# A change to a kernel

A Trainium2 kernel in raw Bass. Each change is traced through the code before it is run; then its result is given, and at the end why.

## The inputs

From the reference program:

~~~python
D_MODEL = 1024
BATCH = 1
SEQ = 512
DEPTH = 2
DEC_BATCH = 8
DEC_SEQ = 8
PAST_LEN = 256
PAGE_SIZE = 128
EPS = 1e-6
DN_HEADS = 4
DN_HEAD_DIM = 128
DN_WIDTH = DN_HEADS * DN_HEAD_DIM
CONV_WIDTH = 4
DN_CHUNK = 64
SWA_GROUPS = ((128, 1), (512, 4), (2048, 16))
N_SWA_GROUPS = len(SWA_GROUPS)
SWA_HEADS = 4
SWA_HEAD_DIM = 64
SWA_WIDTH = N_SWA_GROUPS * SWA_HEADS * SWA_HEAD_DIM
SWA_OUT = SWA_HEADS * SWA_HEAD_DIM
SWA_BLOCK = 128
ROPE_THETA = 10000.0
POOL_WINDOWS = (2, 4, 8, 16)
N_POOL_GROUPS = len(POOL_WINDOWS)
POOL_GROUP = 384
POOL_WIDTH = N_POOL_GROUPS * POOL_GROUP
POOL_BUF = max(POOL_WINDOWS) - 1
N_BRANCH = 3
IN_SIZES = (3 * DN_WIDTH, DN_WIDTH, DN_HEADS, DN_HEADS, 3 * SWA_WIDTH, POOL_WIDTH, N_BRANCH * D_MODEL)
IN_COLS = sum(IN_SIZES)
PEER_KEYS = 128
PEER_EXPERTS = PEER_KEYS * PEER_KEYS
PEER_HEADS = 8
PEER_TOPK = 16
PEER_DKEY = 256
PEER_BLOCK = 128
kernel_name = "hybrid_deltanet_dilated_pool_peer_step"
~~~

The reference program's inputs, by name, type and shape:

~~~text
x_prompt: float32 [1, 512, 1024]
x_sample: float32 [8, 8, 1024]
state_delta: float32 [2, 8, 4, 128, 128]
state_conv: float32 [2, 8, 3, 1536]
cache_win0: float32 [2, 8, 128, 2, 4, 64]
cache_win1: float32 [2, 8, 256, 2, 4, 64]
cache_win2: float32 [2, 8, 256, 2, 4, 64]
state_pool: float32 [2, 8, 15, 1536]
norm_mix: float32 [2, 1024]
w_in: float32 [2, 1024, 8968]
conv_w: float32 [2, 4, 1536]
a_log: float32 [2, 4]
dt_bias: float32 [2, 4]
dn_norm: float32 [2, 128]
w_pool: float32 [2, 4, 384, 384]
pool_scale: float32 [2, 1536]
w_branch: float32 [2, 2304, 1024]
w_out: float32 [2, 1024, 1024]
norm_ffn: float32 [2, 1024]
peer_query: float32 [2, 1024, 2048]
peer_subkeys: float32 [2, 2, 128, 128]
peer_up: float32 [2, 16384, 1024]
peer_down: float32 [2, 16384, 1024]
norm_final: float32 [1024]
~~~

## The kernel

This version passes the check below. Parts that the changes do not touch are left out, as marked.

~~~python
import math
import numpy as np
from contextlib import ExitStack
import concourse.bass as bass
from concourse import mybir
F32 = mybir.dt.float32
U32 = mybir.dt.uint32
ALU = mybir.AluOpType
ACT = mybir.ActivationFunctionType
AX = mybir.AxisListType
D = 1024
DEPTH = 2
SEQ, NB, NT = 512, 8, 8
PAST = 256
EPS = 1e-6
H, HD = 4, 128
QKV = 3 * H * HD
CONV = 4
GROUPS = ((128, 1), (512, 4), (2048, 16))
SLOTS, SD = 4, 64
SW = len(GROUPS) * SLOTS * SD
POOLS = (2, 4, 8, 16)
PG = 384
PW = len(POOLS) * PG
PBUF = max(POOLS) - 1
# ... lines 26 to 32 left out
P = 128
TILES = 5
KT = D // P
NS = NB * NT
TOK = SEQ + NS
HALF = TOK // 2
ROWS = [P, P, P, P, NS]
# ... lines 40 to 44 left out
def cols(n):
    return slice(n * P, n * P + ROWS[n])
_at = 0
CONST = {}
# ... lines 49 to 55 stand in the diff
NEG = -1.0e30
def constants():
    c = np.zeros((P, N_CONST), np.float32)
    def put(name, a):
        o, n = CONST[name]
        c[: a.shape[0], o:o + n] = a.reshape(a.shape[0], -1)
# ... lines 62 to 74 left out
    for _, dil in GROUPS[1:]:
# ... lines 76 to 80 left out
    for _, dil in GROUPS[1:]:
        seg.append((PAST + t - np.arange(PAST)[None]) % dil == 0)
    k = np.arange(32)[None]
    for _, dil in GROUPS:
# ... lines 85 to 88 left out
    ang = pos.astype(np.float32).reshape(TILES, P).T[:, :, None] * inv.astype(np.float32)
    put("cos", np.cos(ang))
    put("sin", np.sin(ang))
    cnt = [1.0 / np.minimum(float(w), np.arange(16) + 1.0) for w in POOLS]
# ... lines 93 to 114 stand in the diff
        self.pe_d = make("pe_d")
        self.pe_e = make("pe_e")
        self.act_a = make("act_a")
        self.act_b = make("act_b")
# ... lines 119 to 123 left out
        self.dve_c = make("dve_c")
# ... lines 125 to 178 stand in the diff
        self.delta_stored = keep("delta_stored")
        self.keys_stored = keep("keys_stored")
        self.merge_in = [keep(f"merge_in{i}") for i in range(MERGE_RING)]
        self.gate_weights = [keep(f"gate_weights{i}") for i in range(GATE_RING)]
# ... lines 183 to 188 left out
AT_MIX, AT_LATE, AT_WORK = 0, 8192, 16384
AT_OC = AT_WORK + 16384
class Room:
    def __init__(self, nc, at, end):
        self.nc, self.at, self.end = nc, at, end
    def __call__(self, name, shape, dt=F32):
        at = self.at
# ... lines 196 to 200 left out
class Link:
    def __init__(self, eng, sem):
        self.eng, self.sem, self.n, self.base = eng, sem, 0, 0
# ... lines 204 to 207 left out
def bc(ap, dim, n):
    v = ap.unsqueeze(dim)
    shape = list(v.shape)
    shape[dim] = n
    return v.broadcast_to(shape)
def table(g, name, rows=P):
    o, n = CONST[name]
    return g.consts[0:rows, o:o + n]
def ident(g, rows=P):
    return table(g, "ident", rows)[:, 0:rows]
def layer(ap, l):
# ... lines 219 to 230 stand in the diff
    if True:
        with nc.Block() as block:
            @block.sync
            def _(sp):
                sp.dma_start(gam[:], gamma.broadcast_to([P, D])).then_inc(s.loaded, 16)
                for to, src in sources:
# ... lines 237 to 242 stand in the diff
                act.wait_ge(s.filled, 1)
# ... lines 244 to 252 left out
                if transposed:
                    for u in range(2 * TILES):
                        n, half = u // 2, u % 2
# ... lines 256 to 272 left out
            if transposed:
                @block.tensor
                def _(pe):
                    for u in range(2 * TILES):
                        n, half = u // 2, u % 2
                        pe.wait_ge(s.dve_b, n + 1)
                        if u >= 4:
                            pe.wait_ge(s.act_c, u - 3)
                        for k in range(4):
                            kk = 4 * half + k
# ... lines 283 to 289 stand in the diff
        pe.wait_ge(free_a, u - BANKS_A + 1)
# ... lines 291 to 294 left out
        last = nc.tensor.matmul(part_b(g, u), weights(k), rhs(k)[:, HALF:TOK], start=k == 0, stop=k == nk - 1)
    last.then_inc(done, 1)
# ... lines 297 to 304 left out
def load_slabs(sp, g, ring, sources, ahead=0):
    slab = (g.s.slab0, g.s.slab1)
    for i, src in enumerate(sources):
# ... lines 308 to 313 left out
def slab_ready(eng, g, i, ahead=0):
# ... lines 315 to 322 left out
def delta_stage(nc, g, t, o, l, slab):
    w_in = layer(t["w_in"], l)
    sb = g.space(AT_LATE)
    zT, cc = sb("zT", [P, 4, TOK]), sb("cc", [P, 12, TOK])
# ... lines 327 to 331 left out
    first = inner.above()
# ... lines 333 to 339 stand in the diff
    s = g.s
    wab = sb("wab", [P, KT, 8])
    ext, tail = sb("ext", [P, 12, EXT]), sb("tail", [P, 12, 27])
    vrows, old, new = sb("vrows", [61, P]), sb("old", [24, QKV]), sb("new", [27, QKV])
# ... lines 344 to 346 left out
    with nc.Block() as block:
        @block.sync
        def _(sp):
            load_slabs(sp, g, ring, slabs, ahead=2)
            sp.wait_ge(s.act_d, 1)
            sp.dma_start(layer(o["conv_p"], l).rearrange("b j c -> (b j) c"), new[0:3]).then_inc(s.stored, 16)
            sp.dma_start(layer(o["conv_s"], l).rearrange("b j c -> (b j) c"), new[3:27]).then_inc(s.stored, 16)
            sp.wait_ge(s.stored, 32)
            sp.wait_ge(s.loaded3, 32)
        @block.tensor
        def _(pe):
            for u in range(16):
# ... lines 359 to 380 left out
                if 0 <= c < NORMED:
# ... lines 382 to 387 left out
                    nc.tensor.matmul(g.ps[:, 5, 0:NS], ones[:], sq[:, c % 4, SEQ:TOK], start=True, stop=True).then_inc(s.pe_e, 1)
                if u == 13:
                    pe.wait_ge(s.dve_b, 1)
                    pe.wait_ge(s.dve_d, NORMED)
                    pe.wait_ge(s.ab_read, 1)
                    for c in range(12):
                        last = nc.tensor.transpose(g.ps[0:27, 5 + c // 4, (c % 4) * P:(c % 4 + 1) * P], tail[:, c, :], ident(g))
# ... lines 395 to 400 stand in the diff
        def _(act):
            act.dma_start(vrows[0:48], layer(t["conv_w"], l).rearrange("w (c p) -> (w c) p", p=P)).then_inc(s.loaded, 16)
            act.dma_start(vrows[48:60], layer(t["pool_scale"].rearrange("l (c p) -> l c p", p=P), l)).then_inc(s.loaded, 16)
            act.dma_start(vrows[60:61], t["dn_norm"][bass.ds(l, 1)]).then_inc(s.loaded, 16)
            act.dma_start(old[:], layer(t["state_conv"], l).rearrange("b j c -> (b j) c")).then_inc(s.loaded, 16)
            act.dma_start(wab[:], rows_of(w_in)[:, :, C_AB:C_AB + 8]).then_inc(s.loaded2, 16)
            act.dma_start(heads[:, 0:4], t["a_log"][bass.ds(l, 1)].broadcast_to([P, 4])).then_inc(s.loaded3, 16)
# ... lines 408 to 490 left out
def heads_of(a, n):
    r = ROWS[n]
    return a[0:r, n * 512:n * 512 + H * r].rearrange("p (h c) -> p h c", h=H)
SQ = 4 * 512 + H * NS
DELTA_STORES = 16 * 5
def delta_chunks(nc, g, t, o, l, zT, cc, vecs, ab, heads, gb, sb, slab):
    s = g.s
    krow, vrow = sb("krow", [P, TILES, 512]), sb("vrow", [P, TILES, 512])
    dec, low, lowm, inv, invT, mid = (sb(n, [P, SQ]) for n in ("dec", "low", "lowm", "inv", "invT", "mid"))
    kbg = sb("kbg", [P, TILES, 512])
    st = sb("st", [P, H, NB, HD])
# ... lines 502 to 508 left out
    row = lambda a, n: a[0:ROWS[n], n, :].rearrange("p (h d) -> p h d", h=H)
    bank = lambda b, r, w: g.ps[0:r, b, 0:H * w].rearrange("p (h c) -> p h c", h=H)
# ... lines 511 to 514 left out
    made = lambda unit: units.index(unit) + 1
# ... lines 516 to 519 left out
    turn = lambda unit: units.index(unit) % 2 if units.index(unit) >= wide else 0
# ... lines 521 to 527 left out
    with nc.Block() as block:
# ... lines 529 to 639 left out
        def _(dve):
# ... lines 641 to 691 left out
            for k, step in enumerate(steps):
# ... lines 693 to 695 left out
                for n, j in step:
# ... lines 697 to 702 stand in the diff
                keep = min(GROUPS[i][0], PAST + NT)
                drop = src.shape[1] + NT - keep
                pool.dma_start(dst[:, 0:keep - NT], src[:, drop:]).then_inc(s.stored2, 16)
# ... lines 706 to 713 left out
            for k, step in enumerate(steps):
                for n, j in step:
# ... lines 716 to 720 left out
                    else:
                        pool.wait_ge(s.pe_a, mixed((n, j - 1)))
                    nc.gpsimd.tensor_tensor(heads_of(lowm, n), heads_of(low, n), bc(level(n, j), 1, H), ALU.mult).then_inc(s.masked, 1)
                    if j == 0:
                        pool.wait_ge(s.masked, made((n, 0)))
                        nc.gpsimd.tensor_tensor(heads_of(invT, n), bc(ident(g, ROWS[n]), 1, H), heads_of(lowm, n), ALU.subtract
# ... lines 727 to 739 stand in the diff
    mean = cl[:].rearrange("p n c -> p (n c)")[:, 0:16].rearrange("p (n h) -> p n h", n=4)
    sd_out = layer(o["delta_s"], l)
    z_of = lambda n: zT[:, :, cols(n)]
    out_bank = lambda n: (3, 1)[n % 2]
    with nc.Block() as block:
        @block.sync
        def _(sp):
            for h in range(H):
                sp.dma_start(st[:, h], layer(t["state_delta"], l)[:, h].rearrange("b d e -> d b e")).then_inc(s.loaded, 16)
            sp.dma_start(slab[:], window_slab(t, l, 0)).then_inc(s.win_slab, 16)
            sp.wait_ge(s.dve_b, 4)
            sp.dma_start(layer(o["delta_p"], l)[0].rearrange("h d e -> d h e"), state[:, 0]).then_inc(s.delta_stored, 16)
            for h in range(H):
                sp.wait_ge(s.dve_c, 2 * h + 2)
                sp.dma_start(sd_out[:, h].rearrange("b d e -> d b e"), st[:, h]).then_inc(s.delta_stored, 16)
        @block.tensor
        def _(pe):
# ... lines 757 to 786 left out
            def turns(n):
# ... lines 788 to 791 left out
                    pe.wait_ge(s.act_a, 5)
# ... lines 793 to 822 stand in the diff
                pe.wait_ge(s.dve_d, 3)
# ... lines 824 to 836 stand in the diff
                    if n >= 2:
                        pe.wait_ge(s.u_copied, n - 1)
                    for h in range(H):
                        last = nc.tensor.matmul(g.ps[:, 6 + n % 2, h * P:(h + 1) * P], heads_of(invT, n)[:, h], row(vrow, n)[:, h],
                                                start=True, stop=True)
                    last.then_inc(s.u_sum, 1)
# ... lines 843 to 852 left out
            sample_carried()
# ... lines 854 to 859 stand in the diff
            turns(1)
# ... lines 861 to 869 left out
            for u in range(2, 2 * H):
# ... lines 871 to 890 stand in the diff
            def turned_w(n):
                act.wait_ge(s.summed, n + 1)
                r = ROWS[n]
                nc.scalar.mul(wT[:, n * 512:n * 512 + H * r], g.ps[:, n % 2, 0:H * r], -1.0).then_inc(s.act_a, 1)
# ... lines 895 to 905 left out
                turned_w(n)
# ... lines 907 to 920 stand in the diff
            act.wait_ge(s.dve_e, 1)
            nc.scalar.activation(rn, rn, ACT.Sqrt).then_inc(s.act_d, 1)
        @block.vector
        def _(dve):
            link = Link(dve, s.link_dve)
            def new_values(n):
                dve.wait_ge(s.x_sum, n)
# ... lines 928 to 996 left out
            for u in range(2, 2 * H):
                sample_state(u)
                if u == 3:
                    dve.wait_ge(s.act_d, 1)
                    dve.wait_ge(s.link_dve, link.base + link.n)
# ... lines 1002 to 1008 stand in the diff
class Gates:
    def __init__(self, nc, g, t, l, sb):
        self.nc, self.g, self.l = nc, g, l
        self.w = rows_of(layer(t["w_in"], l))
        self.rows = layer(t["gate_rows"], l)
        self.ring, self.out = sb("gate_ring", [P, GATE_RING, KT, P]), sb("gate_out", [P, GATE_OUT, TOK])
# ... lines 1015 to 1023 left out
    def project(self, pe, v, bank=7, behind=0):
        nc, g, s = self.nc, self.g, self.g.s
        i, at = v // 2, v % 2 * HALF
# ... lines 1027 to 1034 left out
    def copy(self, act, v, bank=7):
        g, s = self.g, self.g.s
        i, at = v // 2, v % 2 * HALF
        if v % 2 == 0 and (self.l or i >= GATE_OUT):
            act.wait_ge(s.gate_stored[i % GATE_OUT], 16 * (self.l * (GATE_UNITS // GATE_OUT) + i // GATE_OUT))
        act.wait_ge(s.gate_sum, self.l * 2 * GATE_UNITS + v + 1)
# ... lines 1041 to 1047 stand in the diff
    late, sb = g.space(AT_LATE), g.space(AT_WORK)
    vals_s, qkT_s = late("vals_s", [P, SW]), late("qkT_s", [P, 12, NS])
    vals = g.space(AT_VALUES)("vals", [P, 4, SW])
    gates = Gates(nc, g, t, l, sb)
# ... lines 1052 to 1066 stand in the diff
    qk = sb("qk", [P, TILES, 2 * SW])
    tmp = sb("tmp", [P, 2, 4 * 24 * 32])
# ... lines 1069 to 1090 stand in the diff
            for i in range(1, 6):
                if i >= 2:
# ... lines 1093 to 1101 stand in the diff
                pool.wait_ge(s.act_b, 3 * TILES + n + 1)
                if n >= 2:
                    pool.wait_ge(s.dve_a, 2 * (n - 1))
                nc.gpsimd.tensor_tensor(work(n, 2), half(n, 1), trig("sin", n), ALU.mult).then_inc(s.pool_a, 1)
                nc.gpsimd.tensor_tensor(work(n, 3), half(n, 1), trig("cos", n), ALU.mult).then_inc(s.pool_a, 1)
# ... lines 1107 to 1146 left out
        def _(act):
            for i in range(6):
                for n in range(TILES):
# ... lines 1150 to 1154 left out
                    else:
                        nc.scalar.copy(dst[:, 0:WB // 2], g.ps[0:NS, u % 4, 0:WB // 2]).then_inc(s.link_act, 1)
                        nc.scalar.copy(dst[:, WB // 2:WB], g.ps[NS:P, u % 4, 0:WB // 2]).then_inc(s.act_b, 1)
                    if i == 5 and n == 0:
                        act.wait_ge(s.delta_stored, DELTA_STORES * (l + 1))
                    for j in range(3 if i == 5 else 0):
                        v = 3 * n + j
# ... lines 1162 to 1169 stand in the diff
            dve.wait_ge(s.delta_stored, DELTA_STORES * (l + 1))
            for n in range(TILES):
                dve.wait_ge(s.act_b, 3 * TILES + n + 1)
                link(nc.vector.tensor_tensor(work(n, 0), half(n, 0), trig("cos", n), ALU.mult))
                link(nc.vector.tensor_tensor(work(n, 1), half(n, 0), trig("sin", n), ALU.mult))
                dve.wait_ge(s.pool_a, 2 * n + 2)
                nc.vector.tensor_tensor(half(n, 0), work(n, 0), work(n, 2), ALU.subtract).then_inc(s.dve_a, 1)
# ... lines 1177 to 1183 stand in the diff
    units = [(n, h) for n in range(4) for h in range(SLOTS)]
    qT = lambda n, i, h: qkT[(h % 2) * SD:(h % 2 + 1) * SD, 2 * i + h // 2, cols(n)]
    kTt = lambda m0, m1, i, h: qkT[(h % 2) * SD:(h % 2 + 1) * SD, 6 + 2 * i + h // 2, m0 * P:m1 * P]
    def segments(n):
        out, at = [], 0
        for i in range(3):
# ... lines 1190 to 1192 left out
            at += w
        return out, at
    mask = table(g, "amask")
# ... lines 1196 to 1205 stand in the diff
        @block.tensor
# ... lines 1207 to 1303 left out
S_CACHED, S_OWN = 5 * P, QUAD * NT
S_WIDTH = S_CACHED + 3 * S_OWN
S_UNITS = [(half, pair) for half in range(2) for pair in range(2)]
# ... lines 1307 to 1310 left out
    def __init__(self, g, t, l, sb):
        self.g, self.t, self.l = g, t, l
        self.keys = sb("kc", [P, KEY_RING, 5, 256])
        self.values = [sb("vc", [P, QUAD, 5, 256]), sb("vc", [P, QUAD, 5, 256])]
# ... lines 1315 to 1327 left out
def window_samples(nc, g, t, l, vals_s, qkT_s, gates, caches, turned, low, high, slots):
# ... lines 1329 to 1338 left out
    key_group = lambda q: kTc[:, 4 * (q % 10):4 * (q % 10) + 4, :]
# ... lines 1340 to 1345 stand in the diff
        def _(sp):
            for b in range(KEY_RING, NB):
                sp.wait_ge(s.pe_a, (10 * (b - KEY_RING) + 9) // 4 + 1)
                caches.load_keys(sp, b, key_rows[b % KEY_RING])
                if b == KEY_RING + 1:
                    caches.load_values(sp, 1, s.loaded2)
            sp.dma_start(pool_slab(slots, 0), pool_weights(t, l, 0)).then_inc(s.pool_slab, 16)
        @block.tensor
        def _(pe):
# ... lines 1355 to 1366 left out
            def scores(u):
                half, pair = S_UNITS[u]
                bank = score_bank(u)
# ... lines 1370 to 1584 left out
def pool_stage(nc, g, t, o, l, oc, slots, merge):
    s = g.s
    sb, high = g.space(AT_WORK), g.space(AT_OC + PW // P * TOK)
# ... lines 1588 to 1591 left out
    new, old = high("new", [PBUF + NS, PW]), high("old", [NB * PBUF, PW])
# ... lines 1593 to 1601 left out
    with nc.Block() as block:
        @block.sync
        def _(sp):
# ... lines 1605 to 1623 left out
            sp.dma_start(pool_p[0], new[0:PBUF]).then_inc(s.stored, 16)
            for b in range(NB):
                sp.dma_start(pool_s[b, PBUF - NT:], new[PBUF + b * NT:PBUF + (b + 1) * NT]).then_inc(s.stored, 16)
# ... lines 1627 to 1632 stand in the diff
                nc.gpsimd.memset(ext[:, i, :, 0:PBUF], 0.0).then_inc(s.filled, 1)
# ... lines 1634 to 1715 left out
            def rows(k):
                gi = group(k)
                act.wait_ge(s.pe_c, k + 1)
                nc.scalar.copy(new[:, gi * PG:(gi + 1) * PG], g.ps[0:PBUF + NS, 7, 0:PG]).then_inc(s.act_c, 1)
# ... lines 1720 to 1738 left out
        def _(dve):
# ... lines 1740 to 1753 left out
            def means(p):
# ... lines 1755 to 1759 left out
                src, other, span = sums[:, p % 2], spare[:, p % 2], 2
                link(nc.vector.tensor_tensor(src[:, 1:UW], e[:, 1:UW], e[:, 0:UW - 1], ALU.add))
                while span < w:
                    link(nc.vector.tensor_tensor(other[:, 2 * span - 1:UW], src[:, 2 * span - 1:UW], src[:, span - 1:UW - span], ALU.add))
                    src, other, span = other, src, 2 * span
# ... lines 1765 to 1776 left out
            for p in range(POOL_UNITS):
                raw(p)
                if p == 0:
                    old_rows(0)
# ... lines 1781 to 1787 stand in the diff
    def __init__(self, g, t, l, slots):
        self.g, self.l, self.slots = g, l, slots
        self.w_b, self.logits = rows_of(layer(t["w_branch"], l)), layer(t["gate_rows"], l)
# ... lines 1791 to 1796 left out
    def load(self, sp, j):
        sem = self.g.s.merge_in[j % MERGE_RING]
# ... lines 1799 to 1803 left out
class Output:
    ORDER = (4, 0, 1, 2, 3)
    def __init__(self, nc, g, t, l, oc, merge, rows, late):
        self.nc, self.g, self.l, self.merge, self.rows, self.late = nc, g, l, merge, rows, late
        self.src = (g.oa, g.ob, oc)
        self.w_o, self.gamma = rows_of(layer(t["w_out"], l)), t["norm_ffn"][bass.ds(l, 1)]
        sb = g.space(AT_WORK)
        self.merged, self.w_out, self.term = sb("merged", [P, KT, TOK]), sb("w_out", [P, KT, D]), sb("term", [P, TOK])
        self.gam, self.junk, self.ss = sb("gam", [P, D]), sb("junk", [P, D]), sb("ss", [P, 8])
        self.columns = [(j, b) for j in range(KT) for b in range(3)]
        self.units = len(self.columns)
# ... lines 1815 to 1818 left out
    def bank(self, n, i):
        return 7 if n == 4 else 4 + 2 * (n % 2) + i
# ... lines 1821 to 1926 left out
    def __init__(self, room):
        self.places = room[:].rearrange("p (i d) -> p i d", i=LATE)
        parts, at = [], 0
        for shape in ((KT, TOK), (3, KT, P), (2, P), (2, P)):
            n = math.prod(shape)
            names = "abc"[:len(shape)]
            sizes = dict(zip(names, shape))
            parts.append(room[:, at:at + n].rearrange(f"p ({' '.join(names)}) -> p {' '.join(names)}", **sizes))
            at += n
        self.hT, self.ring, self.keys, self.keysT = parts
class Router:
    def __init__(self, nc, g, sb, sc, sc0, ids, gates):
        self.nc, self.g, self.sc, self.sc0, self.ids, self.gates = nc, g, sc, sc0, ids, gates
        self.top, self.at = sb("top", [P, 2, TOPK]), sb("at", [P, 2, TOPK], U32)
        self.atf, self.best = sb("atf", [P, 2, TOPK]), sb("best", [P, TOPK])
        self.pos, self.two = sb("pos", [P, TOPK], U32), sb("two", [P, 2, TOPK], U32)
        self.twof, self.num, self.den = sb("twof", [P, 2, TOPK]), sb("num", [P, 2, TOPK]), sb("den", [P, 2, 2])
        self.cand, self.pick = sb("cand", [P, TOPK * TOPK]), sb("pick", [P, 2, TOPK, TOPK])
# ... lines 1945 to 1995 left out
CHOICES = PH * TOPK
# ... lines 1997 to 2016 left out
def score_expert_stage(nc, g, t, l, rows, sc, sc0, ids, gates, router, late, w_q, out, sb):
# ... lines 2018 to 2039 left out
    with nc.Block() as block:
        @block.sync
        def _(sp):
# ... lines 2043 to 2046 left out
            for u in range(NQ):
                if u >= Q_RING:
                    sp.wait_ge(s.pe_a, asked(u - Q_RING))
                sp.dma_start(late.ring[:, u % Q_RING], w_q(u)).then_inc(unit_ring[u % Q_RING], 16)
            sp.wait_ge(s.normed, 1)
            sp.dma_start(rows[NS:P, 4, :], rows[0:NS, 4, :]).then_inc(s.doubled, 16)
            sp.wait_ge(s.gate_ready, len(HEADS))
            sp.wait_ge(s.routed, len(HEADS))
            sp.dma_start(ids[NS:P, 4, 0:CHOICES // 2], ids[0:NS, 4, CHOICES // 2:]).then_inc(s.doubled, 16)
# ... lines 2056 to 2061 stand in the diff
                elif n < TILES - 1 and c0 % TOPK == 0:
                    pool.wait_ge(s.routed, HEADS.index((n, c0 // TOPK)) + 1)
                for k in range(GROUP):
                    q, c = i * GROUP + k, c0 + k
                    if q == EXTENDED:
                        pool.wait_ge(s.pe_b, NQ)
# ... lines 2068 to 2170 left out
        def _(pe):
# ... lines 2172 to 2220 left out
            for i, (n, c0) in enumerate(BY_GROUP):
# ... lines 2222 to 2234 left out
                for k in range(GROUP):
                    q = i * GROUP + k
                    pe.wait_ge(s.diagonal, q + 1)
# ... lines 2238 to 2240 left out
                    ins.then_inc(s.downs_done, 1)
# ... lines 2242 to 2266 stand in the diff
        g.before = sb("before", [P, 1])
        floor, top = nc.sbuf_base, nc.sbuf_top
        floor = -(-floor // 32) * 32
        g.space = lambda at: Room(nc, floor + 4 * at, top)
        g.ps = ctx.enter_context(nc.psum_tensor("ps", [P, 8, 512], F32))
        with nc.Block() as block:
            @block.sync
            def _(sp):
                sp.dma_start(g.consts[:], t["consts"]).then_inc(s.loaded, 16)
                sp.dma_start(g.x[:, 0:4, :], t["x_prompt"][0].rearrange("(n p) d -> p n d", p=P)).then_inc(s.loaded, 16)
                sp.dma_start(g.x[0:NS, 4, :], t["x_sample"].rearrange("b t d -> (b t) d")).then_inc(s.loaded, 16)
                sp.wait_ge(s.loaded, 48)
            @block.gpsimd
            def _(pool):
# ... lines 2281 to 2287 stand in the diff
            g.oa, g.ob = mix("oa", [P, H, TOK]), mix("ob", [P, 2, TOK])
            slab = g.space(AT_SLAB)("slab", [P, KT, WB])
# ... lines 2290 to 2296 left out
            rows, ids, gates = ffn("rows", [P, TILES, D]), ffn("ids", [P, TILES, CHOICES], U32), ffn("gates", [P, TILES, CHOICES])
# ... lines 2298 to 2303 left out
        with ExitStack() as last:
            rows = g.space(AT_LATE)("rows", [P, TILES, D])
# ... lines 2306 to 2308 left out
                def _(sp):
                    sp.dma_start(o["y_p"][0].rearrange("(n p) d -> p n d", p=P), rows[:, 0:4, :]).then_inc(s.stored, 16)
                    sp.dma_start(o["y_s"].rearrange("b t d -> (b t) d"), rows[0:NS, 4, :]).then_inc(s.stored, 16)
                    sp.wait_ge(s.stored, 32)
# ... lines 2313 to 2317 left out
    rows = min(GROUPS[i][0], SEQ if prompt else PAST + NT)
# ... lines 2319 to 2338 left out
~~~

## The check

Each version is built for the chip and then run in the instruction-level simulator with its race detector on. The run must end, and the outputs must be finite and agree with the reference within bounds. A version can fail by a data race, a semaphore race, a deadlock, NaN or inf, wrong values, a read of memory that it has not written, or a refusal by the build. The simulator fills memory that was never written with NaN and refuses most reads of bytes that still belong to an earlier tile.

## Change 1, to the kernel above

~~~diff
--- before.py
+++ after.py
@@ -49,7 +49,7 @@
 for _name, _n in (("ident", P), ("upper_p", P), ("upper_s", P), ("cap_p", P), ("cap_s", P),
                   ("full_s", P), ("levels", LEVELS * P), ("amask", 256 + 512 + 512), ("smask", 736),
                   ("cos", TILES * 32), ("sin", TILES * 32), ("count", len(POOLS) * 16), ("iota", TOPK),
-                  ("own", NB), ("ident2", NS)):
+                  ("own", NB), ("ident2", NS), ("select", 2 * NS)):
     CONST[_name] = (_at, _n)
     _at += _n
 N_CONST = _at
@@ -93,22 +93,23 @@
     put("count", np.tile(np.stack(cnt)[None], (P, 1, 1)))
     put("iota", np.tile(np.arange(TOPK, dtype=np.float32), (P, 1)))
     put("ident2", i[:, None] % NS == np.arange(NS)[None])
+    token = np.arange(NS)
+    first = 32 * (token % 32 // NT) + token % NT
+    put("select", np.stack([(i[:, None] == first + 24 * a) & (token // 32 == a) for a in range(2)], 1) * 1.0)
     put("own", (i[:, None] // NT == np.arange(NB)[None]) * 1.0)
     return c
 class Semaphores:
-    def __init__(self, make, keep):
+    def __init__(self, make, keep, mixing, experts):
         self.loaded = make("loaded")
         self.loaded2 = make("loaded2")
         self.loaded3 = make("loaded3")
         self.map0 = make("map0")
-        self.map1 = make("map1")
         self.slab0 = make("slab0")
         self.slab1 = make("slab1")
         self.slab_free = make("slab_free")
         self.stored = make("stored")
         self.link_act = make("link_act")
         self.link_dve = make("link_dve")
-        self.link_pool = make("link_pool")
         self.pe_a = make("pe_a")
         self.pe_b = make("pe_b")
         self.pe_c = make("pe_c")
@@ -125,54 +126,52 @@
         self.dve_d = make("dve_d")
         self.dve_e = make("dve_e")
         self.pool_a = make("pool_a")
-        self.pool_b = make("pool_b")
-        self.pool_c = make("pool_c")
-        self.pool_d = make("pool_d")
         self.filled = make("filled")
         self.copied = make("copied")
-        self.numbers = make("numbers")
-        self.paced = make("paced")
-        self.dots_done = make("dots_done")
-        self.downs_done = make("downs_done")
-        self.gelus = make("gelus")
-        self.weighted = make("weighted")
-        self.diagonal = make("diagonal")
         self.summed = make("summed")
-        self.x_copied = make("x_copied")
-        self.gate_in = make("gate_in")
-        self.gate_exp = make("gate_exp")
-        self.gate_ready = make("gate_ready")
-        self.routed = make("routed")
-        self.scored = make("scored")
-        self.doubled = make("doubled")
-        self.values_stored = keep("values_stored")
-        self.gcum = make("gcum")
-        self.masked = make("masked")
-        self.started = make("started")
-        self.inv_sum = make("inv_sum")
-        self.inv_done = make("inv_done")
-        self.u_sum = make("u_sum")
-        self.u_copied = make("u_copied")
-        self.x_sum = make("x_sum")
         self.squared = make("squared")
-        self.w_out_in = make("w_out_in")
-        self.branch_sum = make("branch_sum")
-        self.branch_read = make("branch_read")
-        self.gate_open = make("gate_open")
-        self.merged_done = make("merged_done")
-        self.out_sum = make("out_sum")
-        self.x_added = make("x_added")
-        self.hT_a = make("hT_a")
-        self.hT_b = make("hT_b")
-        self.scored0 = make("scored0")
         self.mean_in = make("mean_in")
         self.rooted = make("rooted")
         self.normed = make("normed")
         self.turned = make("turned")
         self.out_done = make("out_done")
-        self.st_scaled = make("st_scaled")
-        self.ab_read = make("ab_read")
-        self.banks_read = make("banks_read")
+        self.dots_done = experts("dots_done")
+        self.downs_done = experts("downs_done")
+        self.gelus = experts("gelus")
+        self.weighted = experts("weighted")
+        self.diagonal = experts("diagonal")
+        self.x_copied = experts("x_copied")
+        self.gate_in = experts("gate_in")
+        self.gate_exp = experts("gate_exp")
+        self.gate_ready = experts("gate_ready")
+        self.routed = experts("routed")
+        self.scored = experts("scored")
+        self.doubled = experts("doubled")
+        self.w_out_in = experts("w_out_in")
+        self.branch_sum = experts("branch_sum")
+        self.branch_read = experts("branch_read")
+        self.gate_open = experts("gate_open")
+        self.merged_done = experts("merged_done")
+        self.out_sum = experts("out_sum")
+        self.x_added = experts("x_added")
+        self.hT_a = experts("hT_a")
+        self.hT_b = experts("hT_b")
+        self.scored0 = experts("scored0")
+        self.gcum = mixing("gcum")
+        self.masked = mixing("masked")
+        self.started = mixing("started")
+        self.inv_sum = mixing("inv_sum")
+        self.inv_done = mixing("inv_done")
+        self.u_sum = mixing("u_sum")
+        self.u_copied = mixing("u_copied")
+        self.x_sum = mixing("x_sum")
+        self.st_scaled = mixing("st_scaled")
+        self.ab_read = mixing("ab_read")
+        self.banks_read = mixing("banks_read")
+        self.pool_b = mixing("pool_b")
+        self.map1 = mixing("map1")
+        self.paced = mixing("paced")
+        self.values_stored = keep("values_stored")
         self.stored2 = keep("stored2")
         self.pool_slab = keep("pool_slab")
         self.win_slab = keep("win_slab")
@@ -219,12 +218,15 @@
     names = " ".join(f"d{i}" for i in range(len(ap.shape) - 1))
     first = names.split(" ")[0]
     return ap[bass.ds(l, 1)].rearrange(f"a {names} -> (a {first}) {names[len(first) + 1:]}")
-def clear_semaphores(nc, g):
-    with nc.Block() as block:
-        @block.gpsimd
-        def _(pool):
-            for first, last in g.runs:
-                pool.sem_clear(range(first, last + 1))
+def next_semaphores(g):
+    g.turn = 1 - g.turn
+    g.s = g.sets[g.turn]
+def clear_other_set(pool, g):
+    for first, last in g.runs[1 - g.turn]:
+        pool.sem_clear(range(first, last + 1))
+def clear_single(pool, runs):
+    for first, last in runs:
+        pool.sem_clear(range(first, last + 1))
 def norm_stage(nc, g, gamma, rows, sb, transposed=True, sources=()):
     s = g.s
     gam, junk, ss = sb("gam", [P, D]), sb("junk", [P, D]), sb("ss", [P, 8])
@@ -237,6 +239,10 @@
                     sp.dma_start(to, src).then_inc(s.loaded3, 16)
                 if sources:
                     sp.wait_ge(s.loaded3, 16 * len(sources))
+            @block.gpsimd
+            def _(pool):
+                clear_other_set(pool, g)
+                clear_single(pool, g.experts_runs)
             @block.scalar
             def _(act):
                 link = Link(act, s.link_act)
@@ -283,7 +289,7 @@
                             last = nc.tensor.transpose(g.ps[:, u % 4, k * P:k * P + ROWS[n]],
                                                        rows[0:ROWS[n], n, kk * P:(kk + 1) * P], ident(g, ROWS[n]))
                         last.then_inc(s.pe_a, 1)
-    clear_semaphores(nc, g)
+    next_semaphores(g)
 BANKS_A, BANKS_B = 3, 2
 def project(nc, g, pe, u, weights, rhs, nk, done, free_a, free_b):
     if u >= BANKS_A:
@@ -333,7 +339,7 @@
     norm_stage(nc, g, t["norm_mix"][bass.ds(l, 1)], first("rows", [P, TILES, D]), first,
                sources=[(slab_view(ring, i, KT, 512), slabs[i]) for i in range(2)])
     delta_in(nc, g, t, o, l, w_in, zT, cc, vecs, ab, heads, ring, slabs, inner)
-    clear_semaphores(nc, g)
+    next_semaphores(g)
     delta_chunks(nc, g, t, o, l, zT, cc, vecs, ab, heads, gb, chunks, slab)
 NORMED = 2 * H
 def delta_in(nc, g, t, o, l, w_in, zT, cc, vecs, ab, heads, ring, slabs, sb):
@@ -395,6 +401,7 @@
                     last.then_inc(s.pe_d, 1)
         @block.gpsimd
         def _(pool):
+            clear_other_set(pool, g)
             nc.gpsimd.memset(ext[:, :, 0:CONV - 1], 0.0).then_inc(s.filled, 1)
             nc.gpsimd.memset(ab[:], 0.0).then_inc(s.filled, 1)
         @block.scalar
@@ -697,6 +704,7 @@
                     update(n, j)
         @block.gpsimd
         def _(pool):
+            clear_other_set(pool, g)
             heads2 = lambda ap: ap.rearrange("b t v h d -> b t v (h d)")
             for i in range(3):
                 src, dst = heads2(layer(t[f"cache_win{i}"], l)), heads2(layer(o[f"win{i}_s"], l))
@@ -727,13 +735,16 @@
                                                 ).then_inc(s.started, 1)
                 if 0 <= k - 3 < TILES:
                     scale_rows(k - 3)
-    clear_semaphores(nc, g)
+    next_semaphores(g)
     state = low[:, 0:1024].rearrange("p (i h e) -> p i h e", i=2, h=H)
     vnew = low[:, 1024:2048].rearrange("p (i h e) -> p i h e", i=2, h=H)
-    ws = low[:, 2048:2048 + H * NS].rearrange("p (h c) -> p h c", h=H)
+    carried_rows, query_rows = vrow[:, 0:2], vrow[:, 2:4]
+    select = table(g, "select").rearrange("p (a c) -> p a c", a=2)
+    window = lambda half, c: slice((half * 4 + c) * NT - 24 * half, (half * 4 + c) * NT - 24 * half + 32)
+    sample_bank = (5, 7)
     u_rows = inv[:, 0:2048].rearrange("p (n h e) -> p n h e", n=4, h=H)
     sample_new = kbg[0:NS, 4].rearrange("p (h e) -> p h e", h=H)
-    kdm = lowm[0:NS, 0:2048].rearrange("p (i b d) -> p i b d", i=2, b=NB)
+    spread_new = lowm[0:NS, 0:2048].rearrange("p (h b e) -> p h b e", h=H, b=4)
     rows_out = kbg[:, 0:2]
     sq, rn, junk = kbg[:, 2, 0:H * NS], kbg[:, 3, 0:H * NS], kbg[:, 3, H * NS:H * NS + HD]
     wT = mid
@@ -793,30 +804,36 @@
                 for h in range(H):
                     last = nc.tensor.transpose(g.ps[:, 0, h * P:(h + 1) * P], rows_out[:, n % 2, h * HD:(h + 1) * HD], ident(g))
                 last.then_inc(s.turned, 1)
+            def sample_rows(of):
+                for half in range(2):
+                    for h in range(H):
+                        for c in range(4):
+                            last = nc.tensor.matmul(g.ps[32 * c:32 * c + 32, sample_bank[half], h * P:(h + 1) * P], of(h)[:, window(half, c)],
+                                                    st[:, h, 4 * half + c], start=True, stop=True)
+                last.then_inc(s.pe_b, 1)
             def sample_carried():
                 pe.wait_ge(s.loaded, 64)
                 pe.wait_ge(s.act_a, 5)
+                pe.wait_ge(s.u_copied, 4)
+                sample_rows(lambda h: wT[:, 2048 + h * NS:2048 + (h + 1) * NS])
+            def sample_queries():
+                pe.wait_ge(s.act_b, 2)
+                sample_rows(lambda h: cc[:, h, SEQ:TOK])
+            def sample_values():
+                for half in range(2):
+                    nc.tensor.matmul(g.ps[0:NS, 6, :], select[:, half], carried_rows[:, half], start=half == 0, stop=False)
                 for h in range(H):
-                    for b in range(NB):
-                        c = h * NS + b * NT
-                        last = nc.tensor.matmul(g.ps[:, 5, c:c + NT], st[:, h, b], wT[:, 2048 + c:2048 + c + NT], start=True, stop=True)
-                last.then_inc(s.pe_b, 1)
-            def sample_values():
-                pe.wait_ge(s.act_b, 1)
-                pe.wait_ge(s.u_copied, 3)
-                for h in range(H):
-                    nc.tensor.matmul(g.ps[0:NS, 6, h * P:(h + 1) * P], heads_of(invT, 4)[:, h], row(vrow, 4)[:, h], start=True, stop=False)
-                    last = nc.tensor.matmul(g.ps[0:NS, 6, h * P:(h + 1) * P], ws[:, h], ident(g), start=False, stop=True)
+                    last = nc.tensor.matmul(g.ps[0:NS, 6, h * P:(h + 1) * P], heads_of(invT, 4)[:, h], row(vrow, 4)[:, h], start=False,
+                                            stop=h == H - 1)
                 last.then_inc(s.pe_b, 1)
             def sample_outputs():
-                pe.wait_ge(s.act_b, 2)
-                pe.wait_ge(s.u_copied, 4)
+                pe.wait_ge(s.act_b, 5)
                 for h in range(H):
                     c = h * NS
                     nc.tensor.matmul(g.ps[:, 7, c:c + NS], sample_new[:, h], heads_of(dec, 4)[:, h], start=True, stop=False)
-                    for b in range(NB):
-                        last = nc.tensor.matmul(g.ps[:, 7, c + b * NT:c + (b + 1) * NT], st[:, h, b], cc[:, h, SEQ + b * NT:SEQ + (b + 1) * NT],
-                                                start=False, stop=b == NB - 1)
+                    for half in range(2):
+                        last = nc.tensor.matmul(g.ps[:, 7, c:c + NS], query_rows[:, half, h * P:(h + 1) * P], select[:, half],
+                                                start=False, stop=half == 1)
                 last.then_inc(s.pe_b, 1)
             def sample_squares():
                 pe.wait_ge(s.act_c, 1)
@@ -824,13 +841,12 @@
                 nc.tensor.matmul(g.ps[:, 2, 0:H * NS], g.ones[:], sq, start=True, stop=True).then_inc(s.pe_e, 1)
             def sample_states(u):
                 h, half = u // 2, u % 2
-                pe.wait_ge(s.pool_a, h + 1)
+                own = slice(32 * half, 32 * half + 32)
+                pe.wait_ge(s.pool_a, half + 1)
                 if u >= 2:
                     pe.wait_ge(s.dve_c, u - 1)
-                for b in range(4):
-                    last = nc.tensor.matmul(g.ps[:, 5 + half, b * P:(b + 1) * P], kdm[:, h % 2, 4 * half + b], sample_new[:, h],
-                                            start=True, stop=True)
-                last.then_inc(s.pe_a, 1)
+                nc.tensor.matmul(g.ps[:, 5 + half, :], krow[own, 4, h * HD:(h + 1) * HD], spread_new[own, h].rearrange("p b e -> p (b e)"),
+                                 start=True, stop=True).then_inc(s.pe_a, 1)
             for n in range(TILES):
                 r = ROWS[n]
                 if n < 4:
@@ -854,6 +870,7 @@
             outputs(1)
             turns(0)
             carried(2)
+            sample_queries()
             sample_values()
             states(2)
             outputs(2)
@@ -871,20 +888,27 @@
                 sample_states(u)
         @block.gpsimd
         def _(pool):
-            def spread(h):
-                nc.gpsimd.tensor_tensor(kdm[:, h % 2], bc(row(krow, 4)[:, h], 1, NB), bc(table(g, "own", NS), 2, HD), ALU.mult
+            clear_other_set(pool, g)
+            def spread(half):
+                own = slice(32 * half, 32 * half + 32)
+                belongs = table(g, "own", NS)[own, 4 * half:4 * half + 4]
+                new = sample_new[own].unsqueeze(2).broadcast_to([32, H, 4, HD])
+                nc.gpsimd.tensor_tensor(spread_new[own], new, belongs.unsqueeze(1).unsqueeze(3).broadcast_to([32, H, 4, HD]), ALU.mult
                                         ).then_inc(s.pool_a, 1)
             def decayed(h):
                 k = 16 + h * NB
                 nc.gpsimd.tensor_tensor(st[:, h], st[:, h], bc(lastg[:, k:k + NB], 2, HD), ALU.mult).then_inc(s.st_scaled, 1)
+            pool.wait_ge(s.pe_b, 2)
+            decayed(0)
+            decayed(1)
+            pool.wait_ge(s.act_b, 5)
+            pool.wait_ge(s.st_scaled, 2)
             spread(0)
+            pool.wait_ge(s.pool_a, 1)
             spread(1)
-            pool.wait_ge(s.pe_b, 3)
-            for h in range(H):
-                decayed(h)
-                if h + 2 < H:
-                    pool.wait_ge(s.pe_a, 2 * h + 2)
-                    spread(h + 2)
+            pool.wait_ge(s.pool_a, 2)
+            decayed(2)
+            decayed(3)
         @block.scalar
         def _(act):
             link = Link(act, s.link_act)
@@ -907,14 +931,18 @@
             squares(0)
             roots(0)
             act.wait_ge(s.pe_b, 1)
-            nc.scalar.copy(ws, bank(5, P, NS)).then_inc(s.act_b, 1)
+            for half in range(2):
+                nc.scalar.copy(carried_rows[:, half], g.ps[:, sample_bank[half], :]).then_inc(s.act_b, 1)
             squares(1)
             roots(1)
             act.wait_ge(s.pe_b, 2)
+            for half in range(2):
+                nc.scalar.copy(query_rows[:, half], g.ps[:, sample_bank[half], :]).then_inc(s.act_b, 1)
+            act.wait_ge(s.pe_b, 3)
             nc.scalar.copy(sample_new, bank(6, NS, HD)).then_inc(s.act_b, 1)
             squares(2)
             roots(2)
-            act.wait_ge(s.pe_b, 3)
+            act.wait_ge(s.pe_b, 4)
             nc.scalar.activation(sq, g.ps[:, 7, 0:H * NS], ACT.Square).then_inc(s.act_c, 1)
             squares(3)
             roots(3)
@@ -1002,7 +1030,7 @@
                     nc.vector.scalar_tensor_tensor(out=g.oa[:, :, cols(4)], in0=g.oa[:, :, cols(4)], scalar=vecs[:, 60:61],
                                                    in1=rn.rearrange("p (h c) -> p h c", h=H), op0=ALU.mult, op1=ALU.mult
                                                    ).then_inc(s.out_done, 1)
-    clear_semaphores(nc, g)
+    next_semaphores(g)
 GATE_UNITS = 3 * KT
 GATE_RING = 3
 GATE_OUT = 2
@@ -1041,7 +1069,7 @@
         self.nc.scalar.copy(self.out[:, i % GATE_OUT, at:at + HALF], g.ps[:, bank, 0:HALF]).then_inc(s.gate_copied, 1)
 AT_VALUES, AT_SLAB = AT_LATE + 1536, AT_LATE + 4608
 AT_CACHES = AT_WORK + 10368
-AT_PROMPT = AT_WORK + 22168
+AT_PROMPT = AT_WORK + 22000
 def window_slab(t, l, i):
     return rows_of(layer(t["w_in"], l))[:, :, C_B + i * WB:C_B + (i + 1) * WB]
 def window_stage(nc, g, t, o, l, slots, slab):
@@ -1052,15 +1080,27 @@
     turned = sb.above()
     qkT = sb("qkT", [P, 12, SEQ])
     window_in(nc, g, t, o, l, slab, vals, vals_s, qkT, qkT_s, gates, sb.above())
-    clear_semaphores(nc, g)
+    next_semaphores(g)
     places = g.space(AT_CACHES)
     caches = Caches(g, t, l, places)
-    window_prompt(nc, g, l, vals, qkT, gates, caches, g.space(AT_PROMPT))
-    clear_semaphores(nc, g)
+    window_prompt(nc, g, o, l, vals, vals_s, qkT, gates, caches, g.space(AT_PROMPT))
+    next_semaphores(g)
     window_samples(nc, g, t, l, vals_s, qkT_s, gates, caches, turned, g.space(AT_VALUES), places, slots)
-    clear_semaphores(nc, g)
+    next_semaphores(g)
 WB = 384
 VALUE_STORES = 16 * 12
+def store_rows(eng, o, l, kv, rows, done):
+    heads2 = lambda ap: ap.rearrange("b t v h d -> b t v (h d)")
+    count = 0
+    for i in range(3):
+        for n in range(3 if i == 0 else 0, 4):
+            at = n * P if i else 0
+            eng.dma_start(heads2(layer(o[f"win{i}_p"], l))[0, at:at + P, kv], rows(n, i)).then_inc(done, 16)
+            count += 16
+        keep = min(GROUPS[i][0], PAST + NT)
+        eng.dma_start(heads2(layer(o[f"win{i}_s"], l))[:, keep - NT:keep, kv], rows(4, i)).then_inc(done, 16)
+        count += 16
+    assert count == VALUE_STORES
 def window_in(nc, g, t, o, l, slab, vals, vals_s, qkT, qkT_s, gates, sb):
     s = g.s
     ring = (slab, sb("ring", [P, KT, WB]))
@@ -1069,22 +1109,8 @@
     half = lambda n, i: qk[0:ROWS[n], n, :].rearrange("p (h a d) -> p h a d", h=24, a=2)[:, :, i]
     trig = lambda name, n: bc(table(g, name, ROWS[n])[:, n * 32:(n + 1) * 32], 1, 24)
     work = lambda n, i: tmp[0:ROWS[n], n % 2, i * 768:(i + 1) * 768].rearrange("p (h d) -> p h d", h=24)
-    heads2 = lambda ap: ap.rearrange("b t v h d -> b t v (h d)")
     value = lambda n: vals[:, n] if n < 4 else vals_s[0:NS]
     turned = lambda n: qkT[:, :, cols(n)] if n < 4 else qkT_s
-    def store_rows(eng, kv, done):
-        count = 0
-        for i in range(3):
-            src = lambda n: (qk[0:ROWS[n], n, SW + i * 256:SW + (i + 1) * 256], value(n)[:, i * 256:(i + 1) * 256])[kv]
-            for n in range(3 if i == 0 else 0, 4):
-                at = n * P if i else 0
-                eng.dma_start(heads2(layer(o[f"win{i}_p"], l))[0, at:at + P, kv], src(n)).then_inc(done, 16)
-                count += 16
-            keep = min(GROUPS[i][0], PAST + NT)
-            eng.dma_start(heads2(layer(o[f"win{i}_s"], l))[:, keep - NT:keep, kv], src(4)).then_inc(done, 16)
-            count += 16
-        assert count == VALUE_STORES
-        return count
     with nc.Block() as block:
         @block.sync
         def _(sp):
@@ -1093,9 +1119,10 @@
                     sp.wait_ge(s.slab_free, i - 1)
                 sp.dma_start(ring[i % 2][:], window_slab(t, l, i)).then_inc((s.slab0, s.slab1)[i % 2], 16)
             sp.wait_ge(s.dve_a, 2 * TILES)
-            store_rows(sp, 0, s.keys_stored)
+            store_rows(sp, o, l, 0, lambda n, i: qk[0:ROWS[n], n, SW + i * 256:SW + (i + 1) * 256], s.keys_stored)
         @block.gpsimd
         def _(pool):
+            clear_other_set(pool, g)
             pool.wait_ge(s.delta_stored, DELTA_STORES * (l + 1))
             for n in range(TILES):
                 r = ROWS[n]
@@ -1162,8 +1189,6 @@
                         act.wait_ge(s.pe_b, v + 1)
                         nc.scalar.copy(turned(n)[:, 4 * j:4 * j + 4, :],
                                        g.ps[:, 4 + v % 4, :].rearrange("p (k c) -> p k c", k=4)[:, :, 0:ROWS[n]]).then_inc(s.act_c, 1)
-            act.wait_ge(s.act_b, 6 * TILES)
-            store_rows(act, 1, s.values_stored)
         @block.vector
         def _(dve):
             link = Link(dve, s.link_dve)
@@ -1177,7 +1202,7 @@
                 nc.vector.tensor_tensor(half(n, 1), work(n, 1), work(n, 3), ALU.add).then_inc(s.dve_a, 1)
 SEG = (0, 256, 768, 1280)
 LEN_S = (128, 256, 256)
-def window_prompt(nc, g, l, vals, qkT, gates, caches, sb):
+def window_prompt(nc, g, o, l, vals, vals_s, qkT, gates, caches, sb):
     s = g.s
     sc, pT = sb("sc", [P, 2, 1280]), sb("pT", [P, 2, 10, P])
     stat = sb("stat", [P, 2, 4])
@@ -1196,10 +1221,13 @@
     with nc.Block() as block:
         @block.sync
         def _(sp):
+            store_rows(sp, o, l, 1, lambda n, i: (vals[:, n] if n < 4 else vals_s[0:NS])[:, i * 256:(i + 1) * 256], s.values_stored)
             sp.wait_ge(s.keys_stored, (l + 1) * VALUE_STORES)
             caches.ahead(sp)
         @block.gpsimd
         def _(pool):
+            clear_other_set(pool, g)
+            clear_single(pool, g.mixing_runs)
             for i in range(len(units)):
                 gates.store(pool, i)
             pool.wait_ge(s.values_stored, (l + 1) * VALUE_STORES)
@@ -1340,6 +1368,7 @@
     with nc.Block() as block:
         @block.gpsimd
         def _(pool):
+            clear_other_set(pool, g)
             for i in range(first_gate // 2, GATE_UNITS):
                 gates.store(pool, i)
         @block.sync
@@ -1627,6 +1656,7 @@
             sp.wait_ge(s.stored, 16 * (2 + NB))
         @block.gpsimd
         def _(pool):
+            clear_other_set(pool, g)
             for i in range(GATE_OUT):
                 pool.wait_ge(s.gate_stored[i], 16 * (l + 1) * (GATE_UNITS // GATE_OUT))
             for i in range(2):
@@ -1781,7 +1811,7 @@
                 means(p)
                 if p % 3 == 2 and p + 1 < POOL_UNITS:
                     old_rows(p // 3 + 1)
-    clear_semaphores(nc, g)
+    next_semaphores(g)
 BRANCHES = ((4, 0), (2, 4), (12, 6))
 MERGE_RING = 3
 class Merge:
@@ -2056,6 +2086,7 @@
             sp.dma_start(gates[NS:P, 4, 0:CHOICES // 2], gates[0:NS, 4, CHOICES // 2:]).then_inc(s.doubled, 16)
         @block.gpsimd
         def _(pool):
+            clear_other_set(pool, g)
             for i, (n, c0) in enumerate(BY_GROUP):
                 if n == TILES - 1 and c0 == 0:
                     pool.wait_ge(s.doubled, 48)
@@ -2242,25 +2273,40 @@
                 if i == TILE_END[n]:
                     pe.wait_ge(s.downs_done, (i + 1) * GROUP)
                     pe.sem_inc(s.summed, 1)
-    clear_semaphores(nc, g)
+    next_semaphores(g)
 def build(nc, t, o):
     with ExitStack() as ctx:
         g = State()
         sb = lambda name, shape, dt=F32: ctx.enter_context(nc.sbuf_tensor(fresh(name), shape, dt))
         numbers = []
-        def keep(name):
-            return ctx.enter_context(nc.semaphore(name))
-        def make(name):
-            sem = keep(name)
-            numbers.append(sem.num)
-            return sem
-        g.s = Semaphores(make, keep)
-        numbers.sort()
-        g.runs, first = [], numbers[0]
-        for a, b in zip(numbers, numbers[1:] + [None]):
-            if b != a + 1:
-                g.runs.append((first, a))
-                first = b
+        def common():
+            made, numbers = {}, []
+            def once(name):
+                if name not in made:
+                    made[name] = ctx.enter_context(nc.semaphore(name))
+                    numbers.append(made[name].num)
+                return made[name]
+            return once, numbers
+        def runs_of(numbers):
+            numbers, runs = sorted(numbers), []
+            first = numbers[0]
+            for a, b in zip(numbers, numbers[1:] + [None]):
+                if b != a + 1:
+                    runs.append((first, a))
+                    first = b
+            return runs
+        (keep, _), (mixing, of_mixing), (experts, of_experts) = common(), common(), common()
+        def one_set(suffix):
+            numbers = []
+            def make(name):
+                sem = ctx.enter_context(nc.semaphore(name + suffix))
+                numbers.append(sem.num)
+                return sem
+            return Semaphores(make, keep, mixing, experts), runs_of(numbers)
+        pairs = [one_set("_0"), one_set("_1")]
+        g.sets, g.runs, g.turn = [made for made, _ in pairs], [runs for _, runs in pairs], 0
+        g.mixing_runs, g.experts_runs = runs_of(of_mixing), runs_of(of_experts)
+        g.s = g.sets[0]
         s = g.s
         g.consts, g.ones = sb("consts_sb", [P, N_CONST]), sb("ones", [P, P])
         g.x, g.pscale = sb("x", [P, TILES, D]), sb("pscale", [P, PW // P])
@@ -2281,7 +2327,7 @@
                 nc.gpsimd.memset(g.ones[:], 1.0).then_inc(s.filled, 1)
                 nc.gpsimd.memset(g.before[:], 0.0).then_inc(s.filled, 1)
                 pool.wait_ge(s.filled, 2)
-        clear_semaphores(nc, g)
+        next_semaphores(g)
         for l in range(DEPTH):
             mix = g.space(AT_MIX)
             g.hT = mix("hT", [P, KT, TOK])
~~~

### Trace

1. The hunks, in order.
- A constant `select` of 2*NS = 128 columns, and its fill.
- `Semaphores` takes `mixing` and `experts`; some names vanish (`link_pool`, `pool_c`, `pool_d`, `numbers`), others become single.
- `clear_semaphores`, a block of its own, becomes `next_semaphores` (flip of set) plus `clear_other_set` on gpsimd in each following block but that of the final stores; `clear_single` sits in norm_stage (experts) and window_prompt (mixing).
- Delta's second block: `carried_rows`, `query_rows` in `vrow`; `spread_new` in `lowm`; banks 5 and 7; 32-row matmuls; `select` matmuls.
- Pool: `spread(half)`, `decayed` reordered. Act: four bank copies.
- `AT_PROMPT` falls by 168 words.
- Value stores move from act in window_in to sync in window_prompt.
- `build` makes two sets.

2. `select`. For token 0..63, first = 32*(token%32//8) + token%8, and row first+24a of column (a, token) is 1 where token//32 == a. Window (half, c) starts at 8(4*half+c) - 24*half: half 0 gives 0, 8, 16, 24 with 32 columns, to 56; half 1 gives 8, 16, 24, 32, to 64. Sample b = 4+c has its columns at 32+8c, which is offset 24 within the window 8+8c. Row 32c+24+t matches first+24 for half 1. For half 0 the offset is 0. Both halves agree, and every window stays within 64.
The shape: the stack on axis 1 gives [P,2,NS]; `put` flattens it to 128 columns. The comparison `token // 32 == a` broadcasts [64] against [128,64]. Name `i` is used as i[:, None] in the neighbouring line, so it holds P rows. Sound.

3. `sample_rows`: output partitions 32c..32c+31, bank 5 or 7, h*128 columns; lhsT [128,32], rhs `st[:, h, b]` [128,128]. Each is its own group with start and stop; different quadrants and columns, no open group is cut, since every matmul completes at once. Clearing bits does not clear data. All 128 partitions of `carried_rows` are thus written, in both halves and all four heads.

4. `sample_values`: bank 6, rows 0..63. The first matmul starts at 512 columns; the second, half 1, accumulates; then each head accumulates on its 128 columns with stop on the last. One start clears the region once, so additions hold. Operand K = 128 for select and `carried_rows`; K=64 for `heads_of(invT,4)` and `row(vrow,4)`. Meaning: wT is -W, so ws = -W S, added to U. As before, ws was added through the identity. Correct.
`sample_outputs`: per h, start on sample_new, then two accumulations of query rows [128 token-rows, 128 e] against select [128,64], giving [e, token]. Good. The Square reads bank 7 at columns 0..255 after pe_b 4.

5. Where is bank 7 otherwise used? U matmuls use bank 6 + n%2 for n<4, so n=1 and n=3 use 7. `sample_carried` is called after the unit loop; it waits u_copied 4, so all four U sums were read out of banks 6 and 7. Was u_copied made by four increments for n=0..3? `if n >= 2: wait n-1` fits one increment per n, and the old sample_outputs waited 4. Fine. Who else reads `vrow` 0..3? The U matmuls do; u_copied 4 follows act or another engine's copy after them, so overwriting by act after pe_b 1, which follows them on the PE, is ordered.

6. Queries rewrite banks 5 and 7 only after act_b 2, the two copies. `sample_outputs` waits act_b 5: two carried, two queries, one sample_new. It rewrites bank 7 after query copies. pe_b is 1 carried, 2 queries, 3 values, 4 outputs; act's waits 1, 2, 3, 4 match. On the PE, carried comes before sample_queries, sample_queries after `carried(2)`; act copies after `roots(0)`, before `squares(1)`. Does `carried(2)` need act past squares(1)? The act copy of carried needs only pe_b 1; queries need act_b 2. Act then squares(1) needs outputs(1)'s product, already issued. Act waits pe_b 2, issued before states(2) on the PE. `sample_values` no longer waits for act_b 1, but needs `carried_rows`: the sample_queries wait of act_b 2 on the same PE queue covers it. Bank 6's earlier U reader is covered by u_copied 4.

7. Can bank 6 in `sample_values` collide with other PE writes or readers such as `sample_states` at bank 5+half = 6? Those come later; sample_states(0) waits pool_a 1, which follows act_b 5, the copy of bank 6. Bank 5 for half 0: the query copy is act_b 3, before 5. sample_states(1) writes bank 6 after act_b 5. Closed.

8. Pool order: after pe_b 2, decayed(0), (1) scale st; both reads of st by the PE (carried and queries) lie at pe_b 1 and 2. Good: outputs no longer read st. Then spread after act_b 5. pool_a 1, 2 for halves; u=0 waits 1, u=1 waits 2, u=2 waits 1. The PE has no further need of pool before. st_scaled counts: 1..4 in head order; the extra `wait st_scaled 2` is met. The dve waiter of st_scaled for h=2 comes after sample_states; DVE's wait on u=2 must not block pool: pool waits only itself after act_b 5. `sample_states(u>=2)` waits dve_c u-1, dve in turn needs pe_a and st_scaled h+1. No ring.

9. `spread_new` is in `lowm`[0:64, 0:2048]: h*512 + b*128 + e. Rows 32*half..+32 multiply `sample_new` by own columns 4*half..+4: row t//8 = b, so exact. Its inputs start in partition 0 or 32, alike. The state matmul: K=32 at partitions 32*half, lhsT krow rows [32,128], rhs [32,512], output bank 5+half, 512 columns. krow row 4 must be the decay-scaled keys as kdm used; same tensor. Bank layout b*P, same as before. The row tiles 0 and 32 write banks 5 and 6 apart, so no shared bank. Successive row tile matmuls in other banks are separate.
`lowm` size SQ = 2304, fits. Who else uses lowm in this block? The printed names use low, inv, kbg, mid; left-out lines may, but kdm lay on the same bytes.

10. Removed `ws` in low 2048.. frees bytes only. `vrow` readers of old values in this block: `row(vrow,n)` for n=0..3 in U and `row(vrow, 4)` in `sample_values`, as printed; `carried_rows` and `query_rows` leave row 4 alone, and u_rows in inv take over. Closed as far as shown.

11. Semaphore sets. In block k on set A, pool clears set B at its start. B was used in block k-1, whose Block end joins all engines; nobody uses B in block k. The next block uses B, cleared before the join. Each `next_semaphores` but the last, ahead of the final stores, needs one clear in the block after: norm_stage, delta_in, two delta blocks, window_in, prompt, samples, pool_stage, score_expert: all have it. Does the delta second block's clear touch set used in chunks? Yes, the other one. The initial block uses set 0, then set 1 in norm. Norm clears set 0. Per layer flips: norm, delta_in, chunks, second, window_in, prompt, samples, pool, score = 9; the sets alternate steadily anyway, even for the final norm.

12. Is `g.s` taken before a flip and used after? In `delta_chunks`, `s = g.s` is at the top, and the second block, after `next_semaphores(g)` in the same function, uses `s.loaded`, `s.pe_b`, `s.act_a` with no printed `s = g.s` anew. The diff adds none: after the flip come `state = ...`, `vnew`, `carried_rows`, down to `mean`, `sd_out`, `z_of`, `out_bank`, all printed contiguous, then `with nc.Block()`.

13. So does the second block count on the old set? Yes: first-block values remain in it, for example pe_a, act_a after chunks. The second block's pool runs `clear_other_set(pool, g)`. But it is evaluated when the block body is traced, with g.turn flipped, so it clears `g.runs[1 - g.turn]`, which is the set of the closure `s`. The second block thus waits on semaphores still holding the first block's values while pool clears the very same ones. `sp.dma_start(st...).then_inc(s.loaded, 16)` and `sp.wait_ge(s.dve_b, 4)` run unordered with that clear.

14. Could `s` be rebound out of sight? Lines 502-508, 511-514 and 516-527 precede the flip; after it, diff context lines 738 onward are shown through `mean = cl`. A second function boundary would be a `def`; none appears, since names `low`, `kbg`, `vrow` are shared. But is the first block's wait on turned_w, `act.wait_ge(s.summed, n+1)`, in the second block? The U sums `s.u_sum` and `turned_w` are in the second block; `pe.wait_ge(s.act_a, 5)` needs five fresh increments. `s` is never rebound in the function's printed lines.

15. Forecast weighing. In the second block every ordinary semaphore is stale and concurrently cleared by pool: `act.wait_ge(s.summed, n + 1)` against a clear that nothing orders. That is certain at build order, and the race detector meets it first; lost increments could also hang the run. Stale passes may also read unfinished banks, but the unordered clear comes first. The single `mixing` semaphores such as u_sum are an additional suspect, as they are no longer cleared between the two delta blocks, though their use looks confined to one block. A semaphore race is the forecast.

Verdict before the run: it fails with a semaphore race (chance of passing: 14 in 100).

### Result

The version failed with a semaphore race.

~~~text
SemaphoreRace: SP (I-2237) increments semaphore 199:loaded_1 from 0 to 16 but is not ordered after Pool (I-2504), which cleared it: on hardware the increment may land before that and be discarded.
~~~

## Trying a fix

Steps 12 and 13 found it: `loaded_1` (199) is the stale `s.loaded` of the second block in `delta_chunks`; SP's I-2237 is an increment from the `st` loads, Pool's I-2504 the clear. The repair must rebind `s` after that flip.

~~~diff
--- before.py
+++ after.py
@@ -737,4 +737,5 @@
                     scale_rows(k - 3)
     next_semaphores(g)
+    s = g.s
     state = low[:, 0:1024].rearrange("p (i h e) -> p i h e", i=2, h=H)
     vnew = low[:, 1024:2048].rearrange("p (i h e) -> p i h e", i=2, h=H)
~~~

The second block then counts on set 0, cleared in the first, while Pool clears set 1, which it no longer uses. In `build`, `s` stays set 0 for the final stores, which is the cleared set there because the flips come out even. The risk is a hidden fault behind this one: left-out waits on `act_b` or `pe_b`, or a `mixing` or `experts` semaphore reused before its clear. Passing is more likely than not. Chance of passing: 77 in 100.

The patched version passed the check.

The run confirms the rebinding: it cures the fault, adds no order and gives up nothing. No left-out wait failed this check; the patched version was not run on a chip. "counts on set 0" holds in the first layer; nine flips a layer swap the sets in the second. That even count assumes a left-out final `norm_stage`.

## Why change 1 failed

A semaphore clear must be ordered against the increments of every block that counts on that set. Here the clears run inside the next block, and no printed line makes all its other engines wait for them first, so they are safe only for a set which that block leaves idle. The old `clear_semaphores` was a block of its own, over before the next began, and with one set a local `s` kept across it did no harm. A chip could discard the increment, and `pe.wait_ge(s.loaded, 64)` might never be met (not run).

The trace in hindsight. The forecast was right. Steps 12 and 13 decided it. Step 13's "first-block values remain in it, for example pe_a" holds for names that the first block raises, but step 15's "every ordinary semaphore is stale" goes further than the printed lines show: a name that the first block never raises holds no old value, and the message's starting count may be what Pool's clear left, so it does not decide the point. Step 11's "nobody uses B in block k" is false for the second block of `delta_chunks`: the step checked the clears but not the set that each block uses; step 12 put that right. Steps 5, 8 and 9 rested partly on left-out lines. The result settles the doubt of step 14 about an unseen rebinding. The patched version settles the `mixing` suspicion of step 15 for this check: those semaphores are unchanged there.

To carry over. When one semaphore set becomes two that alternate, check every local alias of the set across each flip inside a function, and compare the set that a block counts on with the set that its clear names.
